# A change to a kernel

A Trainium2 kernel in Tile. Each change is traced through the code before it is run; then its result is given, and at the end why.

## The inputs

From the reference program:

~~~python
D_MODEL = 1024
BATCH = 1
SEQ = 256
DEPTH = 4
CHUNK = 64
Q_BLOCK = 128
N_MIXERS = 3
MLA_HEADS = 16
QK_NOPE = 64
QK_ROPE = 32
V_HEAD = 64
Q_LORA = 384
KV_LORA = 256
ROPE_THETA = 10000.0
CONV_WIDTH = 31
POOL_WINDOWS = (2, 4, 8, 16)
POOL_GROUPS = len(POOL_WINDOWS)
D_FF = 4 * D_MODEL
NORM_EPS = 1e-6
NEG_INF = -1e30
kernel_name = "hybrid_mla_conformer_pool_trunk"
_first_inputs = setup_inputs
_narrow_inputs = setup_inputs
~~~

The reference program's inputs, by name, type and shape:

~~~text
x: float32 [1, 256, 1024]
c: float32 [1, 1024]
positions: int32 [1, 256]
ada_w: float32 [4, 1024, 6144]
ada_b: float32 [4, 6144]
norm_g: float32 [4, 4, 1024]
mla_w_dq: float32 [2, 1024, 384]
mla_q_norm_g: float32 [2, 384]
mla_w_uq: float32 [2, 384, 1536]
mla_w_dkv: float32 [2, 1024, 288]
mla_kv_norm_g: float32 [2, 256]
mla_w_ukv: float32 [2, 256, 2048]
mla_w_o: float32 [2, 1024, 1024]
conv_w_pw1: float32 [1, 1024, 2048]
conv_b_pw1: float32 [1, 2048]
conv_w_dw: float32 [1, 31, 1024]
conv_b_dw: float32 [1, 1024]
conv_ln_g: float32 [1, 1024]
conv_ln_b: float32 [1, 1024]
conv_w_pw2: float32 [1, 1024, 1024]
conv_b_pw2: float32 [1, 1024]
pool_w: float32 [1, 4, 256, 256]
pool_b: float32 [1, 4, 256]
pool_scale: float32 [1, 1024]
ffn_w1: float32 [4, 1024, 4096]
ffn_w2: float32 [4, 4096, 1024]
~~~

## The kernel

This version passes the check below. Parts that the changes do not touch are left out, as marked.

~~~python
import math
from contextlib import ExitStack
import numpy as np
import concourse.bass as bass
import concourse.tile as tile
from concourse import mybir
from concourse.masks import make_identity
from concourse._compat import with_exitstack
F32 = mybir.dt.float32
F32R = mybir.dt.float32r
I32 = mybir.dt.int32
BF16 = mybir.dt.bfloat16
AF = mybir.ActivationFunctionType
ALU = mybir.AluOpType
AX = mybir.AxisListType
PSUM = bass.MemoryType.PSUM
P = 128
D = 1024
S = 256
NT = S // P
KT = D // P
DEPTH = 4
HEADS = 16
NOPE = 64
ROPE = 32
VH = 64
QL = 384
KVL = 256
QKD = NOPE + ROPE
CHUNK = 64
CW = 31
EPS = 1e-6
NEG = -1e30
HG = 4
NG = HEADS // HG
NFC = 16
SCALE = 1.0 / math.sqrt(QKD)
NRAW = 5
NADA = 4
NHL = 6
MV = (2, 4, 6)
LATE = 1
GFREE = 2
CF = 14
@with_exitstack
def tile_trunk(ctx: ExitStack, tc: tile.TileContext, x, cT, pos, invf, ada_w, ada_bg,
# ... lines 47 to 50 left out
    V = nc.vector
    A = nc.scalar
    G = nc.gpsimd
    T = nc.tensor
    cp = ctx.enter_context(tc.tile_pool(name="cp", bufs=1))
    raws = ctx.enter_context(tc.tile_pool(name="raws", bufs=NRAW))
    araws = ctx.enter_context(tc.tile_pool(name="araws", bufs=NADA))
    his = ctx.enter_context(tc.tile_pool(name="his", bufs=NHL))
    los = ctx.enter_context(tc.tile_pool(name="los", bufs=NHL))
    act = ctx.enter_context(tc.tile_pool(name="act", bufs=1))
    tmp = ctx.enter_context(tc.tile_pool(name="tmp", bufs=2))
    sm = ctx.enter_context(tc.tile_pool(name="sm", bufs=4))
    ps = ctx.enter_context(tc.tile_pool(name="ps", bufs=1, space=PSUM))
    dr = ctx.enter_context(tc.tile_pool(name="dr", bufs=3, space=bass.MemoryType.DRAM))
    def bank(tag, name):
        return ps.tile([P, 512], F32, tag=tag, name=name, bufs={"y": 4, "h": 3, "ada": 1}[tag])
    ctx.enter_context(tc.manual_schedule(engines={mybir.EngineType.SP}))
    ct_in = cp.tile([P, KT], F32, name="ct_in")
    nc.sync.dma_start(ct_in, cT)
    cp.tile([P, 16], F32, name="align_c")
    xs = cp.tile([P, NT, D], F32, name="xs")
    pos_sb = cp.tile([P, NT], I32, name="pos_sb")
    bg = cp.tile([P, 2, 512], F32, name="bg")
    G.memset(bg, 0.0)
    ident = cp.tile([P, P], F32, name="ident")
    make_identity(nc, ident)
    mhalf = cp.tile([P, 1], F32, name="mhalf")
    G.memset(mhalf, -0.5)
    ones_c = cp.tile([P, 32], F32, name="ones_c")
    G.memset(ones_c, 1.0)
    ones_f = cp.tile([P, P], F32, name="ones_f")
    G.memset(ones_f, 1.0)
    pick = cp.tile([40, 8], F32R, name="pick")
# ... lines 84 to 86 left out
    sh_cols = cp.tile([P, 40], F32, name="sh_cols")
    G.memset(sh_cols, 0.0)
    ones_r = cp.tile([1, P], F32R, name="ones_r")
    V.tensor_copy(ones_r, ones_f[0:1])
    c_act = cp.tile([P, KT, 32], F32, name="c_act")
    A.activation(c_act, ct_in.unsqueeze(2).to_broadcast([P, KT, 32]), AF.Silu)
    sm.tile([P, 40], F32, tag="align_s", name="align_s", bufs=1)
    HALF = (slice(0, 512), slice(512, 1024))
    def rsqrt_eps(*ms, eng=None):
        v = sm.tile([P, 1], F32, tag="v", name="v")
        if len(ms) == 1:
            G.tensor_scalar(v, ms[0], EPS, None, ALU.add)
        elif eng is V:
            line("dve", V.tensor_scalar(v, ms[0], ms[1], EPS, ALU.add, ALU.add))
        else:
            G.tensor_scalar(v, ms[0], ms[1], EPS, ALU.add, ALU.add)
        r = sm.tile([P, 1], F32, tag="r", name="r")
        gate["pow"] = G.tensor_tensor(r, v, mhalf, op=ALU.pow)
        return r
    last = {}
    def line(eng, ins):
        if eng in last:
            nosync(ins, last[eng])
        last[eng] = ins
        return ins
    def sq(src, n, acc):
        junk = tmp.tile([P, 512], BF16, tag="junk", name="junk", bufs=1)
        return A.activation(junk[:, :src.shape[-1]], src, AF.Square, scale=1.0 / math.sqrt(n),
                            accum_out=acc)
    gate = {"act": None, "dve": None, "pool": None, "pe": None, "free": 0}
    def nosync(ins, behind):
        tc.add_manual_dep(ins.ins, behind.ins.name,
                          mybir.DependencyInfo(mybir.DependencyClass.NoSync,
                                               mybir.DependencyReason.DATA),
                          reason="after the chain")
    def after(ins, eng):
        if gate[eng] is not None and -12 < gate["free"] <= 0:
            nosync(ins, gate[eng])
    fetched = {}
    def fetch(src):
        raw = raws.tile([P, D], F32, tag="raw", name="raw")[0:src.shape[0], 0:src.shape[1]]
        nc.sync.dma_start(raw, src)
        fetched[(src.tensor.name, src.offset)] = raw
    loaded = {}
    def load(src, pre=None, lined=False):
        key = (src.tensor.name, src.offset)
        if key in loaded:
            return loaded.pop(key)
        o = (slice(0, src.shape[0]), slice(0, src.shape[1]))
        if key not in fetched:
            fetch(src)
        raw = fetched.pop(key)
        if pre is not None:
            pre(raw)
        h = his.tile([P, D], F32R, tag="hi", name="hi")[o]
        l = los.tile([P, D], F32R, tag="lo", name="lo")[o]
        put = (lambda ins, eng: line(eng, ins)) if lined else after
        put(A.copy(h, raw), "act")
        put(V.tensor_tensor(l, raw, h.bitcast(F32), op=ALU.subtract), "dve")
        gate["free"] -= 1
        return h, l
    rows = {}
# ... lines 149 to 154 left out
    def ada_fetch(n):
        for _ in range(n):
            if nfetched[0] == len(todo):
                return
            i, g, k = todo[nfetched[0]]
            nfetched[0] += 1
            raw = araws.tile([P, 2048], F32, tag="araw", name="araw")
            nc.sync.dma_start(raw, ada_w[i, g, k])
            units.append((i, g, k, raw))
            if k == 5:
                nc.sync.dma_start(bg[0:P:32], ada_bg[i, g])
    ALL = range(KT)
    def ada(n, vec=()):
        for _ in range(n):
            if not units:
                ada_fetch(1)
            if not units:
                return
            i, g, k, raw = units.pop(0)
            if k == 0:
                grp.clear()
            if k in vec:
                ck = c_act[:, k, 0:1]
                first = "acc" not in grp
                if first:
                    grp["acc"] = sum_tiles()
                for h, acc in enumerate(grp["acc"]):
                    sl = slice(D * h, D * h + D)
                    if first:
                        V.tensor_scalar(acc, raw[:, sl], ck, None, ALU.mult)
                    else:
                        V.scalar_tensor_tensor(acc, raw[:, sl], ck, acc,
                                               op0=ALU.mult, op1=ALU.add)
            else:
                ada_mm(c_act[:, k, :], [raw[:, D * h:D * h + D] for h in range(2)],
                       k == KT - 1 and "acc" not in grp)
            if k == KT - 1:
                ada_flush(True)
                if defer[0] is None:
                    ada_row(i, g, grp["pt"])
                else:
                    defer[0].append((i, g, grp["pt"]))
    defer = [None]
    def ada_row(i, g, pt, put=lambda eng, ins: ins):
        row = act.tile([P, 512], F32, tag=f"row{g}", name=f"row{g}", bufs=2 if g == 1 else 1)
        put("dve", V.tensor_tensor(row, pt, bg[:, 0], op=ALU.add))
        if g == 1:
            put("dve", V.tensor_tensor(row, row, bg[:, 1], op=ALU.mult))
        else:
            put("dve", V.scalar_tensor_tensor(row[64:], row[64:], 1.0, bg[64:, 1],
                                              op0=ALU.add, op1=ALU.mult))
        rows[(i, g)] = row
    def sum_tiles():
        if scope[0] is None:
            return [tmp.tile([P, D], F32, tag="xa", name="acc") for _ in range(2)]
        t = scope[0].tile([P, 2 * D], F32, tag="acc", name="acc", bufs=1)
        return [t[:, 0:D], t[:, D:]]
    def ada_flush(stop=False):
        if "acc" in grp:
            ada_mm(ones_c, grp.pop("acc"), stop)
    def ada_mm(lhsT, raw, stop):
        first = "pt" not in grp
        if first:
            grp["pt"] = bank("ada", "adap")
        for j in range(4):
            mm = T.matmul(grp["pt"][32 * j:32 * j + 32, :], lhsT, raw[j // 2][:, HALF[j % 2]],
                          start=first, stop=stop)
            if gate["pe"] is not None:
                nosync(mm, gate["pe"])
        gate["ada"] = mm
    def first_unit(q, u, pt):
        raw = araws.tile([P, 2048], F32, tag="araw", name="araw")
        nc.sync.dma_start(raw, ada_w[0, 0, 2 * q + u])
        for k in range(4):
            T.matmul(pt[32 * k:32 * k + 32, :], c_act[:, 4 * u + k, :],
                     raw[:, 512 * k:512 * k + 512], start=(u == 0), stop=(u == 1))
    def first_cols(q, pt):
        row = tmp.tile([P, 512], F32, tag="v", name="row", bufs=3)
        V.tensor_copy(row, pt)
        b = bank("h", "cols")
        for n in range(4):
            gate["pe"] = T.matmul(b[:, n:n + 1], row[:, n * P:(n + 1) * P], sel,
                                  start=(n == 0), stop=(n == 3), skip_group_check=True)
        c4 = sm.tile([P, 4], F32, tag="c4", name="c4", bufs=2)
        V.tensor_tensor(c4, b[:, 0:4], bias4[:, q], op=ALU.add)
        V.tensor_tensor(c4[:, 2:4], c4[:, 2:4], gain4[:, q], op=ALU.mult)
        return c4
    bias4 = cp.tile([P, 4, 4], F32, name="bias4")
    gain4 = cp.tile([P, 4, 2], F32, name="gain4")
    sel = cp.tile([P, 1], F32, name="sel")
    def first_bias():
        V.tensor_reduce(sel, ident[:, 0:P:32], axis=AX.X, op=ALU.add)
        b = bank("h", "bgc")
        for a in range(2):
            for k in range(4):
                T.matmul(b[:, 16 * a + 4 * k:16 * a + 4 * k + 4], bg[:, a, k * P:(k + 1) * P],
                         ident[:, 0:P:32], start=(a == 0 and k == 0), stop=True,
                         skip_group_check=True)
        src = b[:, 0:32].rearrange("p (a g k t j) -> p a t j g k", a=2, g=2, k=2, t=2, j=2)
        dst = bias4.rearrange("p (j g) (t k) -> p t j g k", j=2, t=2)
# ... lines 255 to 258 left out
    def spread(t, row, j):
        d = dr.tile([2, 512], F32, tag="row", name="rowd")
        ins = nc.gpsimd.dma_start(d, row[64 * j:64 * j + 64:32])
        if gate["pool"] is not None:
            nosync(ins, gate["pool"])
        nc.gpsimd.dma_start(t, d.rearrange("a n -> (a n)").unsqueeze(0).to_broadcast([P, D]))
    def bcast(tag, row, j):
        t = act.tile([P, D], F32, tag=f"bc_{tag}", name=f"bc_{tag}")
        spread(t, row, j)
        bct[tag] = t
    sent = set()
    def gate_row(i):
        if (i, 1) in rows and i not in sent:
            sent.add(i)
            bcast("g", rows[(i, 1)], 0)
    def prep(row):
        bcast("a", row, 1)
        bct["sh"] = row
    def shift_rows(row=None):
        row = bct["sh"] if row is None else row
        b = bank("h", "sh_ps")
        for k in range(4):
            T.matmul(b[:, 2 * k:2 * k + 2], row[:, k * P:(k + 1) * P], ident[:, 0:33:32],
                     start=(k == 0), stop=(k == 3), skip_group_check=True)
        for a in (0, 32):
            A.copy(sh_cols[:, a:a + 8].rearrange("p (j k) -> p j k", j=2),
                   b[:, 0:8].rearrange("p (k j) -> p j k", j=2))
        b2 = bank("h", "shT_ps")
        T.transpose(b2[0:40, 0:P], sh_cols, ident)
        st = act.tile([40, P], F32R, tag="shT", name="shT")
        shc = act.tile([P, 64], F32, tag="shc", name="shc", bufs=2)[:, 0:KT]
        A.copy(shc.rearrange("p (j k) -> p j k", j=2),
               b[:, 0:8].rearrange("p (k j) -> p j k", j=2))
        bct["shc"] = shc
        A.copy(st, b2[0:40, 0:P])
        V.tensor_tensor(st[32:40], b2[32:40, 0:P], st[32:40].bitcast(F32), op=ALU.subtract)
        bct["shT"] = st
    def cols(ms):
        return [ms[:, n:n + 1] for n in range(ms.shape[-1])]
    def squares(t):
        ms = sm.tile([P, 2], F32, tag="ms", name="ms")
        for n, sl in enumerate(HALF):
            line("act", sq(xs[:, t, sl], D, ms[:, n:n + 1]))
        return ms
    def scaled(t):
        xa = tmp.tile([P, D], F32, tag="xa", name="xa")
        for h in range(2):
            sl = slice(512 * h, 512 * h + 512)
            line("dve", V.tensor_tensor(xa[:, sl], xs[:, t, sl], bct["a"][:, sl], op=ALU.mult))
        return xa
    def shifts(h, tag):
        b = bank(tag, "hT_ps")
        line("pe", T.matmul(b, bct["shT"],
                            pick[:, 4 * h:4 * h + 4].unsqueeze(2).to_broadcast([40, 4, P]),
                            start=True, stop=False, skip_group_check=True))
        return b
    def transposed0(xa, r):
        dg = tmp.tile([P, P], F32, tag="dg", name="dg")
        line("act", A.activation(dg, ident, AF.Copy, scale=r))
        bs = []
        for h in range(2):
            b = shifts(h, "h")
            for k in range(4):
                kk = 4 * h + k
                line("pe", T.matmul(b[:, k * P:(k + 1) * P], xa[:, kk * P:(kk + 1) * P], dg,
                                    start=False, stop=True, skip_group_check=True))
            bs.append(b.rearrange("p (k t) -> p k t", k=4))
        return bs
    def transposed1(r, hi, lo):
        xa = tmp.tile([P, D], F32, tag="xa", name="xa")
        bks = []
        for ks in ((0, 1), (2, 3), (4, 5, 6, 7)):
            sl = slice(ks[0] * P, (ks[-1] + 1) * P)
            line("dve", V.scalar_tensor_tensor(xa[:, sl], xs[:, 1, sl], r, bct["a"][:, sl],
                                               op0=ALU.mult, op1=ALU.mult))
# ... lines 334 to 341 left out
        for bk, o, sh in bks:
            gate["dve"] = line("dve", V.scalar_tensor_tensor(
                lo[o], bk, sh, hi[o].bitcast(F32), op0=ALU.add, op1=ALU.subtract))
    def planes():
        t = act.tile([P, 2, KT, S], F32R, tag="hT", name="hT")
        both[0] = t
        return [t[:, 0], t[:, 1]]
    both = [None]
    def start(hi, lo):
        def sums(t):
            ms = sm.tile([P, 2], F32, tag="ms", name="ms")
            for n in range(2):
                sq(xs[:, t, 512 * n:512 * n + 512], D, ms[:, n:n + 1])
            return rsqrt_eps(*cols(ms))
        def transposes(t):
            for kk in range(KT):
                line("pe", T.transpose(bs[kk // 2][:, (kk % 2) * S + t * P:(kk % 2) * S + t * P + P],
                                       xs[:, t, kk * P:(kk + 1) * P], ident))
        def root(t, r):
            dg = tmp.tile([P, P], F32, tag="dg", name="dg")
            A.activation(dg, ident, AF.Copy, scale=r)
            line("pe", T.matmul(rb[:, t * P:(t + 1) * P], ones_f, dg, start=(t == 0), stop=True,
                                skip_group_check=True))
        def down_weights(k):
            for src, w in ((w_dkv, KVL + ROPE), (w_dq, QL)):
                fetch(src[0].rearrange("p k n -> p (k n)")[:, w * k:w * (k + 2)])
        nc.sync.dma_start(xs[:, 0], x[0])
        nc.sync.dma_start(bg[0:P:32], ada_bg[0, 0])
# ... lines 370 to 372 left out
        for t in range(NT):
            rs.append(sums(t))
            transposes(t)
        rb = bank("h", "rb")
        for t in range(NT):
            root(t, rs[t])
        rbs = tmp.tile([P, 512], F32, tag="v", name="rbs", bufs=3)
        A.copy(rbs[:, 0:S], rb[:, 0:S])
        first_bias()
        xnT = [tmp.tile([P, D], F32, tag="xa", name="xnT") for _ in range(2)]
        xnT = [xnT[q // 2][:, 512 * (q % 2):512 * (q % 2) + 512] for q in range(4)]
        for q in range(4):
            V.tensor_tensor(xnT[q].rearrange("p (k t) -> p k t", k=2),
                            bs[q].rearrange("p (k t) -> p k t", k=2),
                            rbs[:, 0:S].unsqueeze(1).to_broadcast([P, 2, S]), op=ALU.mult)
        gate["cols"] = []
        for q in range(4):
            pt = bank("ada" if q % 2 == 0 else "h", "adaf")
# ... lines 391 to 396 left out
            c4 = first_cols(q, pt)
            gate["cols"].append(gate["pe"])
            v = tmp.tile([P, 512], F32, tag="v", name="hv", bufs=3)
            for k in range(2):
                kk = 2 * q + k
                sl = slice(S * k, S * k + S)
                line("act", A.activation(hi[:, kk], xnT[q][:, sl], AF.Identity,
                                         scale=c4[:, 2 + k:3 + k], bias=c4[:, k:k + 1]))
                line("dve", V.tensor_scalar(v[:, sl], xnT[q][:, sl], c4[:, 2 + k:3 + k],
                                            c4[:, k:k + 1], ALU.mult, ALU.add))
            for k in range(2):
                kk = 2 * q + k
                sl = slice(S * k, S * k + S)
                line("dve", V.tensor_tensor(lo[:, kk], v[:, sl], hi[:, kk].bitcast(F32),
                                            op=ALU.subtract))
        last.clear()
        ada_fetch(2)
        rope_tables()
        gate.update(act=None, dve=None)
    def small_loads():
        nc.sync.dma_start(qgs, q_g.rearrange("j p k -> p j k"))
        nc.sync.dma_start(kgs, kv_g.rearrange("j p k -> p j k"))
        for nm, src in (("b1", b_pw1), ("bd", b_dw), ("lg", ln_g), ("lb", ln_b)):
            nc.sync.dma_start(vecs[nm], src[0])
        nc.sync.dma_start(wd, w_dw[0])
    def y_squares(t, ys, n, ms):
        line("act", sq(ys[t][n], D, ms[:, n:n + 1]))
    def y_scaled(t, ys, h):
        v = tmp.tile([P, 512], F32, tag="v", name="v", bufs=3)
        line("dve", V.tensor_tensor(v, ys[t][h], bct["g"][:, HALF[h]], op=ALU.mult))
        return HALF[h], v
    def residual(t, vs, r):
        for sl, v in vs:
            line("dve", V.scalar_tensor_tensor(xs[:, t, sl], v, r, xs[:, t, sl],
                                               op0=ALU.mult, op1=ALU.add))
    def boundary(ys, units, planes=None, tokens=None, early=None, first=None):
        defer[0] = []
        ada(units)
        late, defer[0] = defer[0], None
        last.clear()
        final = planes is None and tokens is None
        m0, m1 = [sm.tile([P, 2], F32, tag="msy", name="msy") for _ in range(NT)]
        y_squares(0, ys, 0, m0)
        y_squares(0, ys, 1, m0)
        v0 = [y_scaled(0, ys, h) for h in range(2)]
        residual(0, v0, rsqrt_eps(*cols(m0)))
        if final:
            nc.sync.dma_start(out[0], xs[:, 0])
        else:
            ms = squares(0)
            xa = scaled(0)
        y_squares(1, ys, 0, m1)
        if not final:
            r = rsqrt_eps(*cols(ms))
            if tokens is not None:
                tokens(xa, r)
                low = early()
            else:
                bs = transposed0(xa, r)
        v1 = [y_scaled(1, ys, 0)]
        y_squares(1, ys, 1, m1)
        r1 = rsqrt_eps(*cols(m1), eng=V)
        v1.append(y_scaled(1, ys, 1))
        if final:
            for v in v1:
                residual(1, [v], r1)
                nc.sync.dma_start(out[1, :, v[0]], xs[:, 1, v[0]])
            return
        def fill0(h):
            o = (slice(None), slice(4 * h, 4 * h + 4), slice(0, P))
            line("act", A.copy(planes[0][o], bs[h]))
            return lambda: line("dve", V.tensor_tensor(
                planes[1][o], bs[h], planes[0][o].bitcast(F32), op=ALU.subtract))
        if tokens is None:
            low = [fill0(h) for h in range(2)]
        residual(1, v1, r1)
        ms = squares(1)
        r = rsqrt_eps(*cols(ms))
        if tokens is not None:
            xa = scaled(1)
            low[0]()
            tokens(xa, r)
            low[1]()
        else:
            for l in low:
                l()
            if first is not None:
                first(0)
            transposed1(r, *planes)
        for a in late:
            ada_row(*a, line)
        gate["pool"] = gate["pow"]
        gate["free"] = GFREE if first is None else 0
    def mm3(o, ah, al, bh, bl, start, stop, behind=None):
        mm = T.matmul(o, ah, bh, start=start, stop=False, skip_group_check=True)
        if behind is not None:
            nosync(mm, behind)
        T.matmul(o, ah, bl, start=False, stop=False, skip_group_check=True)
        return T.matmul(o, al, bh, start=False, stop=stop, skip_group_check=True)
    def colblock(src, hh, hl, name):
        parts = [load(src[p]) for p in range(2)]
        b = bank("h", name)
        def w(p, kk, f):
            s = (kk % 4) * 256 + f * P
            return parts[kk // 4][p][:, s:s + P]
        for kk in range(KT):
            for f in range(2):
                bf = b[:, S * f:S * f + S]
                T.matmul(bf, w(0, kk, f), hh[:, kk], start=(kk == 0 and f == 0), stop=False,
                         skip_group_check=True)
                T.matmul(bf, w(1, kk, f), hh[:, kk], start=False, stop=False,
                         skip_group_check=True)
        for kk in range(KT):
            for f in range(2):
                T.matmul(b[:, S * f:S * f + S], w(0, kk, f), hl[:, kk], start=False,
                         stop=(kk == KT - 1), skip_group_check=True)
        return b
    def headblock(src, hh, hl):
        parts = [load(src[p]) for p in range(2)]
        banks = []
        def tile_of(t):
            ts = slice(t * P, (t + 1) * P)
            b = bank("h", "h0")[:, 0:256]
            banks.append(b)
            n = 0
            for low in (False, True):
                for kk in range(KT):
                    wh, wl = parts[kk // 4]
                    c = slice(256 * (kk % 4), 256 * (kk % 4) + 256)
                    for st, mv in ((hl, wh),) if low else ((hh, wh), (hh, wl)):
                        line("pe", T.matmul(b, st[:, kk, ts], mv[:, c], start=(n == 0),
                                            stop=(n == 3 * KT - 1), skip_group_check=True))
                        n += 1
        return tile_of, banks
    def turned(first, r, put):
        tile_of, banks = first
        tile_of(1)
        g2 = bank("h", "gT")
        for t in range(NT):
            rt = r[:, 256 * t:256 * t + 256]
            put(rt, banks[t])
            for f in range(2):
                T.transpose(g2[:, 256 * f + P * t:256 * f + P * t + P],
                            rt[:, P * f:P * f + P], ident)
        return g2
    def colhalf(parts, pair, f, name):
        b = bank("h", name)
        def w(p, kk):
            s = (kk % 4) * 256 + f * P
            return parts[kk // 4][p][:, s:s + P]
        for kk in range(KT):
            T.matmul(b, w(0, kk), pair[:, :, kk], start=(kk == 0), stop=False,
                     skip_group_check=True)
        for kk in range(KT):
            T.matmul(b[:, 0:S], w(1, kk), pair[:, 0, kk], start=False, stop=(kk == KT - 1),
                     skip_group_check=True)
        return b
    def rowblock(srcs, lh, ll, y, first, last, tiles_first=False):
        parts = [s_ if isinstance(s_, tuple) else load(s_) for s_ in srcs]
        ks = range(len(parts))
        if last:
            order = [(k, t, ns) for t in range(NT) for ns in HALF for k in ks]
# ... lines 559 to 562 left out
        for k, t, ns in order:
            wh, wl = parts[k]
            ts = slice(t * P, (t + 1) * P)
            n = ns.start // 512
            mm = mm3(y[t][n][:, ns.start - 512 * n:ns.stop - 512 * n], lh[k][:, ts], ll[k][:, ts],
                     wh[:, ns], wl[:, ns], start=(first and k == 0), stop=(last and k == ks[-1]))
            if last:
                gate["pe"] = mm
    def y_banks():
        return [[bank("y", f"y{t}{n}") for n in range(2)] for t in range(NT)]
    def ffn(i, h, units, ahead, mid, first):
# ... lines 574 to 577 left out
        with tc.tile_pool(name=f"ffn{i}", bufs=3) as fp:
            scope[0] = fp
            pend = []
            for c in range(NFC):
                r = fp.tile([P, 512], F32, tag="r", name="r", bufs=2)
                gh = fp.tile([P, 512], F32R, tag="gh", name="gh")
                gl = fp.tile([P, 512], F32R, tag="gl", name="gl")
                if c == 0:
                    def put(rt, b):
                        A.activation(rt, b, AF.Relu)
                        A.activation(rt, rt, AF.Square)
# ... lines 589 to 621 left out
    def halves(g):
        return [g[:, 0:S], g[:, S:]]
    cs = cp.tile([P, NT, 2, 16], F32, name="cs")
    sn = cp.tile([P, NT, 2, 16], F32, name="sn")
    def rope_tables():
        nc.sync.dma_start(pos_sb, pos)
        fr = cp.tile([P, 16], F32, name="fr")
        nc.sync.dma_start(fr, invf.to_broadcast([P, 16]))
        pf = sm.tile([P, NT], F32, tag="pf", name="pf", bufs=1)
        V.tensor_copy(pf, pos_sb)
        ang = sm.tile([P, NT, 16], F32, tag="ang", name="ang", bufs=1)
# ... lines 633 to 635 left out
        kq = sm.tile([P, NT, 16], F32, tag="kq", name="kq", bufs=1)
# ... lines 637 to 657 left out
    def rope(t, src, dst, nh):
        def bc(tab):
            return tab[:, t].unsqueeze(1).to_broadcast([P, nh, 2, 16])
        X = src.rearrange("p h (a f) -> p h a f", a=2)
        w = nh * ROPE
        pool = sm if nh == 1 else tmp
        ab = pool.tile([P, 2 * w], F32, tag="ra" if nh == 1 else "xa", name="ra", bufs=2)
# ... lines 665 to 670 left out
    def mla(i, h, units, ahead):
# ... lines 672 to 674 left out
        with tc.tile_pool(name=f"mla{i}", bufs=1) as mp:
            qg, kg = qgs[:, j], kgs[:, j]
            kT = mp.tile([P, HG, S], F32, name="kT")
            qT = mp.tile([P, HG, S], F32, name="qT")
            ends = mp.tile([P, 2, NT, 128], F32, name="ends")[:, :, :, 0:QKD + 2]
# ... lines 680 to 683 left out
            qr = mp.tile([P, NT, HEADS, ROPE], F32, name="qr")
# ... lines 685 to 697 left out
            def stats(bs, rank):
                ms = sm.tile([P, 2], F32, tag="ms", name="ms")
                for t in range(NT):
                    line("act", sq(bs[t][:, :rank], rank, ms[:, t:t + 1]))
                v = sm.tile([P, 2], F32, tag="v2", name="v2", bufs=2)
                G.tensor_scalar(v, ms, EPS, None, ALU.add)
                r = sm.tile([P, 2], F32, tag="r2", name="r2", bufs=2)
                G.tensor_tensor(r, v, mhalf.to_broadcast([P, 2]), op=ALU.pow)
                return r
            def normed(bs, rank, r, nm, behind=None):
                pbs = [bank("h", f"{nm}T") for _ in range((rank + 255) // 256)]
                for t in range(NT):
                    cn = tmp.tile([P, D], F32, tag="xa", name="cn")
# ... lines 711 to 719 left out
            def gained(pts, gains, nm):
                hi = mp.tile([P, len(pts), S], F32R, name=f"{nm}_hi")
                lo = mp.tile([P, len(pts), S], F32R, name=f"{nm}_lo")
                for k, b in enumerate(pts):
                    line("act", A.activation(hi[:, k], b, AF.Copy, scale=gains[:, k:k + 1]))
                for k, b in enumerate(pts):
                    line("dve", V.scalar_tensor_tensor(lo[:, k], b, gains[:, k:k + 1],
                                                       hi[:, k].bitcast(F32),
                                                       op0=ALU.mult, op1=ALU.subtract))
                return hi, lo
# ... lines 730 to 750 left out
            def up_weights(g):
                fetch(w_ukv[j, g])
                fetch(w_uq[j, g])
            oh, ol = planes()
            def last_rows():
                n = QKD + 2
                b = bank("h", "ends_ps")
                for w in range(2):
                    for t in range(NT):
                        c0 = w * S + t * P
                        T.transpose(b[0:n, c0:c0 + P], ends[:, w, t], ident)
                A.copy(qT[NOPE:n], b[NOPE:n, 0:S].unsqueeze(1).to_broadcast([n - NOPE, HG, S]))
                V.tensor_copy(kT[NOPE:n],
                              b[NOPE:n, S:].unsqueeze(1).to_broadcast([n - NOPE, HG, S]))
            def heads(dst, b):
                b = b.rearrange("p (f t) -> p f t", f=2)
                A.copy(dst[0:NOPE, 0:HG:2], b[0:NOPE])
                V.tensor_copy(dst[0:NOPE, 1:HG:2], b[NOPE:])
            def keys(g):
                v_ = mp.tile([P, NT, HG, VH], F32, tag="v", name="v_sb", bufs=2)
# ... lines 771 to 787 left out
            def query_rope():
                ws = [w_qr0, w_qr1]
                for t in range(NT):
                    b = bank("h", "qr_ps")
                    ts = slice(t * P, (t + 1) * P)
                    for k in range(3):
                        wh, wl = ws[k // 2]
                        c = slice(512 * (k % 2), 512 * (k % 2) + 512)
                        mm3(b, cqh[:, k, ts], cql[:, k, ts], wh[:, c], wl[:, c],
                            start=(k == 0), stop=(k == 2))
                    rope(t, b.rearrange("p (h d) -> p h d", h=HEADS), qr[:, t], HEADS)
# ... lines 799 to 816 left out
            def project(g):
                if g == 1:
                    ada(units[1], vec)
                v_ = keys(g)
                if g == 0:
                    last_rows()
                    query_rope()
                queries(g)
                return kT, qT, v_
            def scores(g, kT, qT, v_, tag="y"):
                n = QKD + 2
                p0 = mp.tile([P, HG, P], F32, tag="p0", name="p0")
                p1 = mp.tile([P, HG, S], F32, tag="p1", name="p1")
                mx = sm.tile([P, NT, HG], F32, tag="mx", name="mx")
                nm = sm.tile([P, NT, HG], F32, tag="nm", name="nm")
                su = sm.tile([P, NT, HG], F32, tag="su", name="su")
                rc = sm.tile([P, NT, HG], F32, tag="rc", name="rc")
# ... lines 834 to 852 left out
            def values(g, p0, p1, v_, tag="y"):
                ptA = mp.tile([P, HG, S], F32, tag="ptA", name="ptA")
                ptB = mp.tile([P, HG, P], F32, tag="p0", name="ptB")
# ... lines 856 to 876 left out
            def out_rows(g):
                rowblock([w_o[j, 2 * g + k] for k in range(2)],
                         [oh[:, 2 * g + k] for k in range(2)],
                         [ol[:, 2 * g + k] for k in range(2)], y, g == 0, False)
# ... lines 881 to 901 left out
    def conv(i, h, units, ahead, first):
        j = i // 3
        hh, hl = h
        with tc.tile_pool(name=f"conv{i}", bufs=1) as vp:
            scope[0] = vp
            i32 = vp.tile([P, 32], F32, name="i32")
# ... lines 908 to 911 left out
            up = [vp.tile([P, 288], F32, name=f"up{k}") for k in range(3)]
# ... lines 913 to 916 left out
            def taps(m, u4, dg, c0, w):
                b = bank("h", "dw_ps")
                for mm in range(8):
                    for q in range(4):
                        T.matmul(b[32 * q:32 * q + 32, 0:w], dg[:, mm, q, :],
                                 u4[:, q, mm + c0:mm + c0 + w], start=(mm == 0), stop=(mm == 7))
                uc = vp.tile([P, 512], F32, tag="uc", name="uc", bufs=2)
                A.activation(uc[:, 0:w], b[:, 0:w], AF.Identity, bias=vecs["bd"][:, m:m + 1])
                for t in range(w // P):
                    T.transpose(ctok[c0 // P + t][m // 4][:, (m % 4) * P:(m % 4) * P + P],
                                uc[:, t * P:(t + 1) * P], ident)
            def diags(m):
                dg = vp.tile([P, 8, 4, 32], F32, tag="dg", name="dg", bufs=2)
                V.tensor_tensor(dg, wd[:, m].rearrange("p (a b) -> p a b", a=8).unsqueeze(3)
                                .to_broadcast([P, 8, 4, 32]),
                                i32.unsqueeze(1).unsqueeze(1).to_broadcast([P, 8, 4, 32]),
                                op=ALU.mult)
                return dg
            def spread_taps(m, ud):
                u4 = vp.tile([P, 4, 264], F32, tag="u4", name="u4", bufs=3)
                for jj in range(4):
                    nc.sync.dma_start(u4[32 * jj:32 * jj + 32],
                                      ud[:, :, 8 * jj:8 * jj + 264].rearrange("b r t -> r b t"))
                return m, u4
# ... lines 941 to 943 left out
            for m in range(KT):
# ... lines 945 to 947 left out
                if m == 0:
                    hb = turned(first, vp.tile([P, 512], F32, tag="uc", name="r0", bufs=2), A.copy)
                else:
                    hb = colblock(w_pw1[j, m], hh, hl, "pw1")
                sg = vp.tile([P, S], F32, tag="sg", name="sg", bufs=2)
                sgi = A.activation(sg, hb[:, S:], AF.Sigmoid, bias=vecs["b1"][:, 8 + m:9 + m])
                u = up[m % 3]
                V.scalar_tensor_tensor(u[:, 30:286], hb[:, :S], vecs["b1"][:, m:m + 1], sg,
                                       op0=ALU.add, op1=ALU.mult)
                ud = dr.tile([4, 32, 288], F32, tag="ud", name="ud")
                nc.sync.dma_start(ud.rearrange("b r t -> (b r) t"), u)
                uds.append((m, ud))
                if m > 0:
                    pend.append(spread_taps(*uds.pop(0)))
                if m > 0:
                    dgs.append(diags(m - 1))
                if len(pend) == 2:
                    taps(*pend.pop(0), dgs.pop(0), 0, S)
                ada(units[m], vec=ALL)
                gate_row(i)
            pend.append(spread_taps(*uds.pop(0)))
            dgs.append(diags(KT - 1))
            b2h, b2l = load(b_pw2[j])
            wp = [load(w_pw2[j, k]) for k in range(4)]
            nosync(A.activation(vp.tile([P, 1], F32, name="warm"), vecs["lb"][:, 0:1], AF.Silu),
                   sgi)
# ... lines 974 to 980 left out
            for t in range(NT):
                st = sm.tile([P, 2, 6], F32, tag="st", name="st")
                for n in range(2):
                    V.bn_stats(st[:, n], ctok[t][n])
                mv = sm.tile([P, 2], F32, tag="mv", name="mv")
                V.bn_aggr(mv, st)
                r = rsqrt_eps(mv[:, 1:2])
                xn = tmp.tile([P, D], F32, tag="xa", name="un")
                for n in range(2):
                    V.tensor_scalar(xn[:, 512 * n:512 * n + 512], ctok[t][n], mv[:, 0:1], r,
                                    ALU.subtract, ALU.mult)
                un.append(xn)
            ada(units[8])
            ada_flush()
            scope[0] = None
            y = y_banks()
            for t in range(NT):
                ts = slice(t * P, (t + 1) * P)
                for n in range(2):
                    ns = slice(512 * n, 512 * n + 512)
                    T.matmul(y[t][n], ones_r, b2h[:, ns], start=True, stop=False, skip_group_check=True)
                    T.matmul(y[t][n], ones_r, b2l[:, ns], start=False, stop=False, skip_group_check=True)
                for g in range(2):
                    b = bank("h", "sT_ps")
# ... lines 1005 to 1007 left out
                    sv = vp.tile([P, 4, 264], F32, tag="u4", name="sv", bufs=3)
                    sv = sv.rearrange("p a b -> p (a b)")[:, 0:512].rearrange("p (a b) -> p a b",
                                                                              a=4)
                    for k in range(4):
                        kk = 4 * g + k
                        A.activation(sv[:, k], b[:, k * P:(k + 1) * P], AF.Silu,
                                     scale=vecs["lg"][:, kk:kk + 1], bias=vecs["lb"][:, kk:kk + 1])
                    o = (slice(None), slice(4 * g, 4 * g + 4), ts)
                    V.tensor_copy(sh_[o], sv)
                    V.tensor_tensor(sl_[o], sv, sh_[o].bitcast(F32), op=ALU.subtract)
            rowblock(wp, [sh_[:, k] for k in range(4)],
                     [sl_[:, k] for k in range(4)], y, False, False, tiles_first=True)
            ada_fetch(ahead)
            rowblock([w_pw2[j, 4 + k] for k in range(4)], [sh_[:, 4 + k] for k in range(4)],
                     [sl_[:, 4 + k] for k in range(4)], y, False, True)
        return y
    def pool_consts(pp, j):
        psc = pp.tile([P, D], F32, name="psc")
        nc.sync.dma_start(psc, pool_s[j].to_broadcast([P, D]))
        band = pp.tile([P, 4, NT, P + 16], F32, name="band")
        nc.sync.dma_start(band, pool_band)
        shb = pp.tile([P, D], F32, name="shb")
        spread(shb, bct["sh"], 0)
        return psc, band, shb
    def pool(i, head, consts, units, ahead):
        j = i // 3
        psc, band, shb = consts
        def gains(raw):
            r = raw.rearrange("p (g k d) -> p g k d", g=2, k=2)
            for g in range(2):
                sl = 512 * gains.n + 256 * g
                V.tensor_tensor(r[:, g], r[:, g],
                                psc[:, sl:sl + 256].unsqueeze(1).to_broadcast([P, 2, 256]),
                                op=ALU.mult)
            gains.n += 1
        gains.n = 0
        for k in range(2):
            fetch(pool_w[j, k])
        fetch(pool_b[j])
        wp = [load(pool_w[j, k], gains) for k in range(2)]
        bias = fetched.pop((pool_b[j].tensor.name, pool_b[j].offset))
        V.tensor_tensor(bias, bias, psc[0:1, :], op=ALU.mult)
        hs = []
        ph, pl = planes()
        def tokens(xa, r):
            for h in range(2):
                sl = slice(512 * h, 512 * h + 512)
                line("dve", V.scalar_tensor_tensor(xa[:, sl], xa[:, sl], r, shb[:, sl],
                                                   op0=ALU.mult, op1=ALU.add))
            hs.append(xa)
        def means(t, h, b=None):
            if b is None:
                b = bank("h", "pT_ps")
                for k in range(4 if t else 0):
                    kk = 4 * h + k
                    T.matmul(b[:, k * P:k * P + 16], hs[0][:, kk * P:(kk + 1) * P],
                             band[:, kk // 2, 0, P:P + 16], start=(k == 0), stop=False,
                             skip_group_check=True)
                if t and len(hs) == 1:
                    return b
            for k in range(4):
                kk = 4 * h + k
                T.matmul(b[:, k * P:(k + 1) * P], hs[t][:, kk * P:(kk + 1) * P],
                         band[:, kk // 2, t, 0:P], start=(t == 0 and k == 0), stop=True,
                         skip_group_check=True)
            o = (slice(None), slice(4 * h, 4 * h + 4), slice(t * P, (t + 1) * P))
            b = b.rearrange("p (k t) -> p k t", k=4)
            gate["act"] = line("act", A.copy(ph[o], b))
            def low():
                gate["dve"] = line("dve", V.tensor_tensor(pl[o], b, ph[o].bitcast(F32),
                                                          op=ALU.subtract))
            return low
        ahead1 = []
        def early():
            low = [means(0, h) for h in range(2)]
            ahead1.append(means(1, 0))
            return low
        head(tokens=tokens, early=early)
        for low in [means(1, 0, ahead1[0]), means(1, 1)]:
            low()
        gate["free"] = 0
        bcast("g", rows[(i, 1)], 0)
        prep(rows[(i, 2)])
        ada(units)
        y = y_banks()
        for t in range(NT):
            ts = slice(t * P, (t + 1) * P)
            for n in range(2):
                T.matmul(y[t][n], ones_f[0:1], bias[:, 512 * n:512 * n + 512], start=True,
                         stop=False, skip_group_check=True)
            for low in range(2):
                for g in range(4):
                    for k in range(2):
                        ws = slice((2 * (g % 2) + k) * 256, (2 * (g % 2) + k) * 256 + 256)
                        for q in ((0, 1), (0,))[low]:
                            T.matmul(y[t][g // 2][:, 256 * (g % 2):256 * (g % 2) + 256],
                                     (ph, pl)[low][:, 2 * g + k, ts], wp[g // 2][q][:, ws],
                                     start=False, stop=(low == 1 and k == 1),
                                     skip_group_check=True)
        return y
    MIX = {
        0: ([2, 4, 2, 3, 3, 2], 0, 1),
        1: ([0, 0, 2, 0, 1, 2, 1, 0, 1], 2, 3),
        2: (2, 4, 3),
        3: ([0, 0, 0, 0, 0, 0], 0, 0),
    }
    FF = {
        0: ([1, 1, 1, 1, 1, 2, 1, 1, 1, 1, 1, 1, 1, 1, 0, 0], 1, 3),
        1: ([1, 1, 1, 2, 1, 1, 2, 1, 1, 2, 1, 1, 1, 1, 0, 0], 2, 4),
        2: ([1, 1, 1, 1, 2, 1, 2, 1, 2, 1, 1, 2, 1, 2, 1, 0], 2, 0),
        3: ([0] * NFC, 0, 0),
    }
    qgs = cp.tile([P, q_g.shape[0], 3], F32, name="qgs")
    kgs = cp.tile([P, kv_g.shape[0], 2], F32, name="kgs")
    vecs = {nm: cp.tile([P, w], F32, name=f"cv_{nm}")
            for nm, w in (("b1", 16), ("bd", 8), ("lg", 8), ("lb", 8))}
    wd = cp.tile([P, KT, 32], F32, name="wd")
    y = consts = None
    for s in range(nsub + 1):
        i, m = s // 2, s % 2
        sched = (FF if m else MIX).get(i)
        def head(**kw):
            boundary(y, sched[1], **kw)
        if s == nsub:
            boundary(y, 0)
        elif m == 0 and i % 3 == 2:
            y = pool(i, head, consts, sched[0], sched[2])
            pp.close()
        else:
            hi, lo = planes()
            first = None
            if m or i % 3 == 1:
                first = headblock(w1[i, 0] if m else w_pw1[i // 3, 0], hi, lo)
            if s == 0:
                start(hi, lo)
                small_loads()
            else:
                head(planes=(hi, lo), first=first and first[0])
            if m:
                if i % 3 == 1:
                    pp = ExitStack()
                    pool_p = pp.enter_context(tc.tile_pool(name=f"pool{i + 1}", bufs=1))
                def mid():
                    if i + 1 < DEPTH:
                        prep(rows[(i + 1, 0)])
                        if (i + 1) % 3 != 2:
                            shift_rows()
                    if i % 3 == 1:
                        nonlocal consts
                        consts = pool_consts(pool_p, (i + 1) // 3)
                        shift_rows(rows[(i + 1, 2)])
# ... lines 1159 to 1162 left out
def layout(inp):
    def f(a):
        return np.ascontiguousarray(np.asarray(a))
# ... lines 1166 to 1215 left out
    o["pool_s"] = f(n["pool_scale"].reshape(npl, 1, D))
    band = np.zeros((4, S, S), np.float32)
    for g in range(4):
        for t in range(S):
            n_ = min(t + 1, 2 << g)
            band[g, t - n_ + 1:t + 1, t] = np.float32(1.0) / np.float32(n_)
            band[g, t, t] -= np.float32(1.0)
    o["pool_band"] = np.zeros((P, 4, NT, P + 16), np.float32)
    o["pool_band"][:, :, 0] = band[:, :P, :P + 16].transpose(1, 0, 2)
    o["pool_band"][:, :, 1, :P] = band[:, P:, P:].transpose(1, 0, 2)
    o["w1"] = f(n["ffn_w1"].reshape(DEPTH, 2, 4, P, NFC, 256).transpose(0, 4, 1, 3, 2, 5)
                .reshape(DEPTH, NFC, 2, P, D))
    o["w2"] = f(n["ffn_w2"].reshape(DEPTH, 4 * KT, P, D))
    return o
_OUT = (NT, P, D)
def kernel(**inputs):
# ... lines 1232 to 1237 left out
    for name, a in layout(inputs).items():
        arrays[f"in_{name}_dram"] = a
        args.append(nc.dram_tensor(f"in_{name}_dram", a.shape, _mybir.dt.from_np(a.dtype),
                                   kind="ExternalInput").ap())
    args.append(nc.dram_tensor("out_0_dram", _OUT, _mybir.dt.from_np(np.dtype("float32")),
# ... lines 1243 to 1248 left out
~~~

## The check

Each version is built for the chip and then run in the instruction-level simulator with its race detector on. The run must end, and the outputs must be finite and agree with the reference within bounds. A version can fail by a data race, a semaphore race, a deadlock, NaN or inf, wrong values, a read of memory that it has not written, or a refusal by the build. The simulator fills memory that was never written with NaN and refuses most reads of bytes that still belong to an earlier tile. Tile gives a tile its slot at its first write; tiles of one tag take their slots in the order in which the code first writes them, while other ready work may be reordered; a deadlock over slots is found when the kernel is built.

## Change 1, to the kernel above

~~~diff
--- before.py
+++ after.py
@@ -216,9 +216,13 @@
         first = "pt" not in grp
         if first:
             grp["pt"] = bank("ada", "adap")
-        for j in range(4):
+        mm = None
+        for j in (2, 3, 0, 1):
+            prev = mm
             mm = T.matmul(grp["pt"][32 * j:32 * j + 32, :], lhsT, raw[j // 2][:, HALF[j % 2]],
                           start=first, stop=stop)
+            if prev is not None:
+                nosync(mm, prev)
             if gate["pe"] is not None:
                 nosync(mm, gate["pe"])
         gate["ada"] = mm
@@ -448,15 +452,16 @@
         y_squares(1, ys, 0, m1)
         if not final:
             r = rsqrt_eps(*cols(ms))
-            if tokens is not None:
-                tokens(xa, r)
-                low = early()
-            else:
+            if tokens is None:
                 bs = transposed0(xa, r)
         v1 = [y_scaled(1, ys, 0)]
+        if tokens is not None:
+            tokens(xa, r)
         y_squares(1, ys, 1, m1)
         r1 = rsqrt_eps(*cols(m1), eng=V)
         v1.append(y_scaled(1, ys, 1))
+        if tokens is not None:
+            low = early()
         if final:
             for v in v1:
                 residual(1, [v], r1)
@@ -470,13 +475,16 @@
         if tokens is None:
             low = [fill0(h) for h in range(2)]
         residual(1, v1, r1)
+        if tokens is not None:
+            low[0][0]()
         ms = squares(1)
         r = rsqrt_eps(*cols(ms))
         if tokens is not None:
+            low[1][0]()
             xa = scaled(1)
-            low[0]()
+            low[0][1]()
             tokens(xa, r)
-            low[1]()
+            low[1][1]()
         else:
             for l in low:
                 l()
@@ -1055,66 +1063,81 @@
                 line("dve", V.scalar_tensor_tensor(xa[:, sl], xa[:, sl], r, shb[:, sl],
                                                    op0=ALU.mult, op1=ALU.add))
             hs.append(xa)
-        def means(t, h, b=None):
-            if b is None:
-                b = bank("h", "pT_ps")
-                for k in range(4 if t else 0):
-                    kk = 4 * h + k
-                    T.matmul(b[:, k * P:k * P + 16], hs[0][:, kk * P:(kk + 1) * P],
-                             band[:, kk // 2, 0, P:P + 16], start=(k == 0), stop=False,
-                             skip_group_check=True)
-                if t and len(hs) == 1:
-                    return b
+        def spill(h):
+            b = bank("h", "pT_ps")
             for k in range(4):
                 kk = 4 * h + k
-                T.matmul(b[:, k * P:(k + 1) * P], hs[t][:, kk * P:(kk + 1) * P],
-                         band[:, kk // 2, t, 0:P], start=(t == 0 and k == 0), stop=True,
-                         skip_group_check=True)
+                line("pe", T.matmul(b[:, k * P:k * P + 16], hs[0][:, kk * P:(kk + 1) * P],
+                                    band[:, kk // 2, 0, P:P + 16], start=(k == 0), stop=False,
+                                    skip_group_check=True))
+            return b
+        def means(t, h, b=None):
+            b = b or bank("h", "pT_ps")
+            for k in range(4):
+                kk = 4 * h + k
+                gate["pe"] = line("pe", T.matmul(
+                    b[:, k * P:(k + 1) * P], hs[t][:, kk * P:(kk + 1) * P],
+                    band[:, kk // 2, t, 0:P], start=(t == 0 and k == 0), stop=True,
+                    skip_group_check=True))
             o = (slice(None), slice(4 * h, 4 * h + 4), slice(t * P, (t + 1) * P))
             b = b.rearrange("p (k t) -> p k t", k=4)
-            gate["act"] = line("act", A.copy(ph[o], b))
+            def high():
+                gate["act"] = line("act", A.copy(ph[o], b))
             def low():
                 gate["dve"] = line("dve", V.tensor_tensor(pl[o], b, ph[o].bitcast(F32),
                                                           op=ALU.subtract))
-            return low
-        ahead1 = []
+            return high, low
+        def product(t, low):
+            ts = slice(t * P, (t + 1) * P)
+            for g in range(4):
+                for k in range(2):
+                    ws = slice((2 * (g % 2) + k) * 256, (2 * (g % 2) + k) * 256 + 256)
+                    for q in ((0, 1), (0,))[low]:
+                        line("pe", T.matmul(y[t][g // 2][:, 256 * (g % 2):256 * (g % 2) + 256],
+                                            (ph, pl)[low][:, 2 * g + k, ts], wp[g // 2][q][:, ws],
+                                            start=False, stop=(low == 1 and k == 1),
+                                            skip_group_check=True))
+        def biased(t):
+            for n in range(2):
+                line("pe", T.matmul(y[t][n], ones_f[0:1], bias[:, 512 * n:512 * n + 512],
+                                    start=True, stop=False, skip_group_check=True))
+        y = y_banks()
+        spilt = []
         def early():
-            low = [means(0, h) for h in range(2)]
-            ahead1.append(means(1, 0))
-            return low
+            parts = [means(0, h) for h in range(2)]
+            spilt.append(spill(0))
+            biased(0)
+            product(0, 0)
+            return parts
         head(tokens=tokens, early=early)
-        for low in [means(1, 0, ahead1[0]), means(1, 1)]:
+        for k in range(2):
+            fetch(w1[i, 0, k])
+        ada_fetch(ahead)
+        spilt.append(spill(1))
+        parts = [means(1, h, spilt[h]) for h in range(2)]
+        for high, _ in parts:
+            high()
+        for _, low in parts:
             low()
         gate["free"] = 0
         bcast("g", rows[(i, 1)], 0)
         prep(rows[(i, 2)])
+        biased(1)
+        product(0, 1)
+        product(1, 0)
+        product(1, 1)
         ada(units)
-        y = y_banks()
-        for t in range(NT):
-            ts = slice(t * P, (t + 1) * P)
-            for n in range(2):
-                T.matmul(y[t][n], ones_f[0:1], bias[:, 512 * n:512 * n + 512], start=True,
-                         stop=False, skip_group_check=True)
-            for low in range(2):
-                for g in range(4):
-                    for k in range(2):
-                        ws = slice((2 * (g % 2) + k) * 256, (2 * (g % 2) + k) * 256 + 256)
-                        for q in ((0, 1), (0,))[low]:
-                            T.matmul(y[t][g // 2][:, 256 * (g % 2):256 * (g % 2) + 256],
-                                     (ph, pl)[low][:, 2 * g + k, ts], wp[g // 2][q][:, ws],
-                                     start=False, stop=(low == 1 and k == 1),
-                                     skip_group_check=True)
         return y
     MIX = {
         0: ([2, 4, 2, 3, 3, 2], 0, 1),
-        1: ([0, 0, 2, 0, 1, 2, 1, 0, 1], 2, 3),
+        1: ([0, 0, 2, 0, 1, 2, 1, 1, 0], 1, 3),
         2: (2, 4, 3),
         3: ([0, 0, 0, 0, 0, 0], 0, 0),
     }
     FF = {
-        0: ([1, 1, 1, 1, 1, 2, 1, 1, 1, 1, 1, 1, 1, 1, 0, 0], 1, 3),
-        1: ([1, 1, 1, 2, 1, 1, 2, 1, 1, 2, 1, 1, 1, 1, 0, 0], 2, 4),
-        2: ([1, 1, 1, 1, 2, 1, 2, 1, 2, 1, 1, 2, 1, 2, 1, 0], 2, 0),
+        0: ([1, 1, 2, 1, 1, 2, 1, 1, 2, 1, 1, 1, 1, 1, 0, 0], 1, 3),
+        1: ([2, 1, 1, 2, 1, 2, 1, 2, 1, 2, 1, 2, 1, 2, 0, 0], 1, 4),
+        2: ([1, 1, 1, 1, 1, 1, 1, 1, 1, 1, 2, 1, 1, 2, 1, 0], 1, 0),
         3: ([0] * NFC, 0, 0),
     }
     qgs = cp.tile([P, q_g.shape[0], 3], F32, name="qgs")
~~~

### Trace

1. Hunks in order.
- `ada_mm`: column quadrants now go `(2, 3, 0, 1)`, chained by NoSync. It touches the "ada" bank, 32-partition slices and `raw[0..1]`.
- `boundary`, first hunk: for a pool mixer, `tokens` moves behind the first `y_scaled(1, ...)`, and `early()` moves behind the second. It touches `xa`, the "h" banks and the "y" banks.
- `boundary`, second hunk: closures become pairs. `low[0][0]` and `low[1][0]` are the ACT copies into `ph`; `low[n][1]` are the DVE subtractions into `pl`.
- `pool`: `spill`, `means`, `product` and `biased` appear, and `y_banks()` moves before `head`. `early` gains `biased(0)` and `product(0, 0)`. Fetches of `w1[i, 0, k]` and `ada_fetch(ahead)` are added.
- `MIX` and `FF`: unit counts change for `araw` tiles and rows.

2. `ada_mm`. For j = 2 the output is partitions 64..95 with `raw[1][:, HALF[0]]`; j = 3 uses `HALF[1]`; j = 0 and 1 use `raw[0]`. The four slices are the same as before, each in its own quadrant. With `start=first`, the Trainium skill's PSUM page says a first matmul clears bits per bank and written quadrant, so the order of quadrants does not matter. The edge `nosync(mm, prev)` points from later to earlier in the code, so it makes no cycle. `gate["ada"] = mm` still holds the last one.

3. Unit counts. Old total, with boundaries: 16 + (15+1) + (7+2) + (17+2) + (2+4) + (20+2) = 88. New total: 16 + (17+1) + (7+1) + (21+1) + 6 + (17+1) = 88. The order of `todo` is left out. By the end of layer 1's FFN the new count is 64 where the old one was 60, and at c = 12, where `mid` runs, it is 62 against 59, so rows wanted in `mid` come no later. In `conv`, the count after m = 7 is 16+18+1+7 = 42 against 40 before, so `gate_row` is not later there either. `units[8]` is 0, and `ada_flush()` then flushes the part accumulated at m = 6 and 7. No missing row is visible.

4. Which `y` does `boundary` read? `head` closes over the outer `y` of the trunk; `pool` assigns its own local `y`. The outer one is replaced only when `pool` returns. So the old banks are read by `y_squares` and `y_scaled`, and the new tiles are distinct.

5. Does the new `y` run out of slots? Tag "y" has 4 slots, all held by the old `y`. A tile gets its slot at first write, which is `biased(0)` inside `early()`. By then every read of the old banks has been written in the code: squares and scaling for t = 0 and t = 1. Two banks free up without waiting for the new product; the PE chain behind them holds `means(0, h)` and `spill(0)`, which need `xa` only. No slot cycle here.

6. Tag "h" has 3 slots. `early` takes `means(0, 0)`, `means(0, 1)` and `spill(0)`: three. The fourth, `spill(1)`, comes after `head`, by which time `low[0]` and `low[1]` have both run their copy and subtraction. That fits. `hs[0]` is still used by `spill(1)` in an "xa" slot; `scaled(1)` takes the second of two. `spill(0)` writes 16 columns per block with `start` on k = 0; `means(1, 0)` then accumulates on those columns and overwrites the others, whose bits are clear.

7. `product(0, 0)` inside `early`: who has written `ph` before it? The sequence is:
`parts = [means(0, h) for h in range(2)]`
`spilt.append(spill(0))`
`biased(0)`
`product(0, 0)`
`return parts`
In this version `means` no longer copies. It ends with `def high(): gate["act"] = line("act", A.copy(ph[o], b))` and `return high, low`; neither closure is called inside `early`.

8. Running it by hand. `means(0, 0)` writes its bank and returns two closures; `means(0, 1)` does the same. `product(0, 0)` at g = 0, k = 0, q = 0 issues a matmul whose stationary operand is `(ph, pl)[0][:, 0, 0:128]`, so `ph[:, 0, 0:128]`. The middle trip g = 2, k = 0 reads `ph[:, 4, 0:128]`; the last, g = 3, k = 1, reads `ph[:, 7, 0:128]`. All sixteen matmuls read token half 0 of `ph`.

9. Could an earlier line have filled those bytes? `ph, pl = planes()` makes a new tile of tag "hT", in the pool `act` with one slot. Between that call and `early`, `tokens` writes only `xa`; the `planes[0]` writes of `fill0` and `transposed1` run only where `tokens is None`; `squares`, `scaled` and `residual` write other tiles. The first write to this tile is `low[0][0]()`, and `boundary` calls that only after `low = early()` and `residual(1, v1, r1)`. The second half's copy, `low[1][0]()`, comes later still.

10. Does a dependency repair the order? Tile derives its dependencies from accesses in the order the code makes them. The matmuls precede the copies, so the copy becomes a write after a read, not the producer of that read. Scheduling cannot move the copy in front. The read therefore meets a tile with no content of its own: either the bytes of the preceding "hT" tile, the former layer's planes, or unwritten memory. The simulator refuses most reads of an earlier tile's bytes, and memory that was never written is filled with NaN.

11. Remaining places. `product(0, 1)`, `product(1, 0)` and `product(1, 1)` follow the `high` and `low` calls that fill what they read. `biased(1)` opens its two banks before `product(1, 0)`. `fetch(w1[i, 0, k])` stores under the key that the later `load(src[p])` looks up, and `raw` has five slots. None of these comes ahead of step 8.

12. Weighing. The fault of steps 7 to 10 is certain on every schedule, because the order of the code itself places the read before the first write. It should be met at the pool mixer, layer 2. The form is most probably a read of never-written data or of another tile's data. A build stop over a tile with no slot, or NaN, is a lesser possibility.

Verdict before the run: it reads memory that it has not written, or goes out of bounds (chance of passing: 4 in 100).

### Result

The version read memory that it had not written, or went out of bounds.

~~~text
RuntimeError: Attempt to read data for sbuf tensor hT_6401 (id: 1019) accessed memory that's potentially conflicting with
  - hT_4611 (line 350, id: 708)
~~~

## Trying a fix

Steps 7 to 10 of the trace found this fault. `hT_6401` is the `ph`/`pl` tile that `product(0, 0)` reads; `hT_4611` is the earlier tile of the single-slot "hT" tag. The product has to follow the second `high()`, still inside `boundary`.

~~~diff
--- before.py
+++ after.py
@@ -1108,6 +1108,8 @@
             spilt.append(spill(0))
             biased(0)
-            product(0, 0)
-            return parts
+            def filled():
+                parts[1][0]()
+                product(0, 0)
+            return [parts[0], (filled, parts[1][1])]
         head(tokens=tokens, early=early)
         for k in range(2):
~~~

`boundary` calls `low[0][0]()` and then `low[1][0]()`, so both copies of token half 0 precede `product(0, 0)`. In the PE chain that product now waits on the ACT copies and still precedes `spill(1)`; neither copy waits on that product, so no cycle appears. No tile is added. The remaining risk is a fault in the rescheduled rows or unit counts that the stopped run hid. Chance of passing: 85 in 100.

The patched version passed the check.

The run passed, so the order is cured: `product(0, 0)` now runs in `filled`, after both copies of token half 0, and `biased(0)` stays in `early()`. What is given up is issuing that product before `residual(1, v1, r1)`. The place inside `boundary` is a choice and not a need, as the try put it: only the order after both copies matters for this fault. The pass covers the quadrant order and unit counts only together with the rest, and the patched version was not run on a chip. The printed code shows no other place to mend.

## Why change 1 failed

Tile takes dependencies in code order, so a copy that stands behind the read of its own bytes becomes a write after a read and cannot supply them. The order is set by where `high` is called, not by where it is defined. Before the change `means` copied as it ran, and the products came after `head`.

On a chip (not run) the code has the products multiply another tile's bytes, which would give wrong sums.

The trace in hindsight. The verdict before the run was right. Steps 7 to 9 decided it. Step 10 offered two forms of the read; the message settles that the bytes belonged to an earlier "hT" tile. Recounted: 88 units in both tables, 64 against 60, 42 against 40, and 16 matmuls all hold. The pass of the patched version agrees with steps 5 and 6 that no slot cycle arises.

Step 1 is false where it lists `means` among the functions that appear: it stood in `pool` before and was rewritten. A wording in step 5 is false too: "`means(0, h)` and `spill(0)`, which need `xa` only". They also read `band`, loaded earlier by `pool_consts`; the outcome is unaffected. Step 3 rests partly on the left-out order of `todo`.

To carry over. When a helper that wrote a tile is changed to return closures that write it later, find where each closure is called and check that every reader meant to get the bytes that it writes, including ones newly moved earlier, comes after that call in code order. A reader of other bytes of the tile need not wait for it.
